# A change to a kernel

A Trainium2 kernel in raw Bass. Each change is traced through the code before it is run; then its result is given, and at the end why.

## The inputs

From the reference program:

~~~python
D_MODEL = 2048
BATCH = 1
SEQ = 256
DEPTH = 1
HEAD_DIM = 128
N_HEADS = D_MODEL // HEAD_DIM
MIX_W = N_HEADS * HEAD_DIM
A_HEADS = 3 * N_HEADS // 8
C_HEADS = N_HEADS // 4
B_HEADS = N_HEADS - A_HEADS - C_HEADS
A_W = A_HEADS * HEAD_DIM
B_W = B_HEADS * HEAD_DIM
C_W = C_HEADS * HEAD_DIM
DIL_PATTERNS = ((128, 1), (512, 4), (2048, 16))
BAND_BLK = 128
NSA_KV = 2
NSA_GROUP = B_HEADS // NSA_KV
KV_W = NSA_KV * HEAD_DIM
CMP_LEN = 32
CMP_STRIDE = 16
SLC_LEN = 64
SLC_TOPN = 8
NSA_WINDOW = 512
FORCE = 1e4
MOBA_BLK = 256
MOBA_TOPK = 3
GATHER_QBLK = 16
REL_BUCKETS = 32
REL_MAX_DIST = 1024
PEER_HEADS = 8
PEER_NKEYS = 128
PEER_EXPERTS = PEER_NKEYS * PEER_NKEYS
PEER_DQ = 256
PEER_TOPK = 16
PEER_TOKBLK = 128
PLE_DIM = 256
EPS = 1e-6
PROJ_SPLITS = (A_W, A_W, A_W, B_W, KV_W, KV_W, KV_W, KV_W, KV_W, KV_W, 3 * B_HEADS, C_W, C_W, C_W)
PROJ_COLS = sum(PROJ_SPLITS)
PROJ_BOUNDS = tuple(int(c) for c in np.cumsum(PROJ_SPLITS)[:-1])
_drawn_inputs = setup_inputs
def setup_inputs(seed: int = 0) -> dict:
    key = jax.random.key(seed)
    k = jax.random.split(key, 20)
    f32 = jnp.float32
    def nrm(kk, shape, scale):
        return jax.random.normal(kk, shape, f32) * scale
    return {
        'x': nrm(k[0], (BATCH, SEQ, D_MODEL), 1.0),
        'p': nrm(k[1], (DEPTH, BATCH, SEQ, PLE_DIM), 1.0),
        'ln_mix': 1.0 + nrm(k[2], (DEPTH, D_MODEL), 0.02),
        'w_in': nrm(k[3], (DEPTH, D_MODEL, PROJ_COLS), D_MODEL ** -0.5),
        'cmp_wk': nrm(k[4], (DEPTH, CMP_LEN, HEAD_DIM, HEAD_DIM), (CMP_LEN * HEAD_DIM) ** -0.5),
        'cmp_wv': nrm(k[5], (DEPTH, CMP_LEN, HEAD_DIM, HEAD_DIM), (CMP_LEN * HEAD_DIM) ** -0.5),
        'cmp_pos': nrm(k[6], (DEPTH, CMP_LEN, HEAD_DIM), 0.1),
        'out_norm': 1.0 + nrm(k[7], (DEPTH, MIX_W), 0.02),
        'w_out': nrm(k[8], (DEPTH, MIX_W, D_MODEL), MIX_W ** -0.5),
        'rel_bias': nrm(k[9], (REL_BUCKETS, N_HEADS), 0.5),
        'ln_ffn': 1.0 + nrm(k[10], (DEPTH, D_MODEL), 0.02),
        'peer_wq': nrm(k[11], (DEPTH, D_MODEL, PEER_HEADS * PEER_DQ), D_MODEL ** -0.5),
        'peer_keys': nrm(k[12], (DEPTH, PEER_HEADS, 2, PEER_NKEYS, PEER_DQ // 2), (PEER_DQ // 2) ** -0.5),
        'peer_u': nrm(k[13], (DEPTH, PEER_EXPERTS, D_MODEL), D_MODEL ** -0.5),
        'peer_v': nrm(k[14], (DEPTH, PEER_EXPERTS, D_MODEL), PEER_HEADS ** -0.5),
        'ln_ple': 1.0 + nrm(k[15], (DEPTH, D_MODEL), 0.02),
        'ple_gate': nrm(k[16], (DEPTH, D_MODEL, D_MODEL), D_MODEL ** -0.5),
        'ple_proj': nrm(k[17], (DEPTH, PLE_DIM, D_MODEL), PLE_DIM ** -0.5),
        'ln_final': 1.0 + nrm(k[18], (D_MODEL,), 0.02),
    }
def setup_inputs(seed=0):
    import zlib
    import numpy as np
    out = dict(_drawn_inputs(seed))
    spreads = {}
    factors = {'out_norm': 2.83, 'ln_ffn': 8.617, 'ln_ple': 64.0, 'ln_final': 8.126}
    for name, (base, spread) in spreads.items():
        noise = np.random.default_rng([zlib.crc32(name.encode()), seed]).standard_normal(out[name].shape)
        drawn = base * np.exp(spread * noise) if base else spread * noise
        out[name] = __import__('jax').numpy.asarray(drawn.astype(out[name].dtype))
    for name, factor in factors.items():
        out[name] = (out[name] * factor).astype(out[name].dtype)
    return out
~~~

## The kernel

This version passes the check below. Parts that the changes do not touch are left out, as marked.

~~~python
import math
import numpy as np
import concourse.bass as bass
from concourse import mybir
SEQ, D, HD = 256, 2048, 128
P = 128
TT = SEQ // P
KT = D // P
A_H, B_H, C_H, KV = 6, 6, 4, 2
NH = A_H + B_H + C_H
GROUP = B_H // KV
GATES = 3 * B_H
CMP_LEN, CMP_STRIDE = 32, 16
NCMP = (SEQ - CMP_LEN) // CMP_STRIDE + 1
NCMP0 = (P - CMP_LEN) // CMP_STRIDE + 1
PEER_H, NKEYS, TOPK = 8, 128, 16
PLE = 256
BUCKETS, MAX_DIST = 32, 1024
EPS = 1e-6
# ... lines 20 to 28 left out
UNITS = VCC + C_H
GATE_COL = QC * P
V_UNITS = [*range(VA, VA + A_H), *range(VS, VS + KV), *range(VW, VW + KV), *range(VCC, VCC + C_H)]
CHUNK_K, CHUNK_C = 8, 256
RING = 4
GRING = 8
SLOTS = PEER_H * TOPK
QUARTERS = 4
VCOL = D // QUARTERS
VBLK = QUARTERS - 1
VRING = 4
VROWS = 8
VBODY = 8
TOKB = 4
# ... lines 43 to 71 left out
class Steps:
    def __init__(self, eng, sem):
        self.eng, self.sem, self.n, self.base = eng, sem, 0, 0
    def did(self, ins):
        ins.then_inc(self.sem, 1)
        self.n += 1
    def wait(self):
        self.eng.wait_ge(self.sem, self.base + self.n)
    def wait_apart(self):
        self.wait()
        self.eng.nop(nofuse=True)
    def enter(self, turn, per_turn):
        self.before, self.per_turn = self.n, per_turn
# ... lines 85 to 88 left out
def build(nc, x, p, ln_mix, w_in, cmp_wk, cmp_wv, cmp_pos, out_norm, w_out, rel_bias, ln_ffn, peer_wq,
          peer_keys, peer_u, peer_v, ln_ple, ple_gate, ple_proj, ln_final, table, out):
    fp32, f32r, i32, u32 = mybir.dt.float32, mybir.dt.float32r, mybir.dt.int32, mybir.dt.uint32
    ALU, ACT, AX = mybir.AluOpType, mybir.ActivationFunctionType, mybir.AxisListType
    base = -(-nc.sbuf_base // 64) * 64
    size = {fp32: 4, f32r: 4, i32: 4, u32: 4}
    def at(name, offset, shape, dt=fp32):
        return nc.alloc_sbuf_tensor_at(name, shape, dt, offset=base + offset)
    def placer(start):
        cursor = [start]
        def place(name, shape, dt=fp32):
            o = cursor[0]
            cursor[0] += -(-int(np.prod(shape[1:])) * size[dt] // 32) * 32
            return at(name, o, shape, dt)
        return place, cursor
    KB = 1024
    hres = at("hres", 0, [P, TT, D])
    xn = at("xn", 16 * KB, [P, TT, D])
    gain = at("gain", 32 * KB, [P, D])
    bias = at("bias", 16 * KB, [P, NH, RLEN])
    raw = [at(f"raw{r}", (40 + 8 * r) * KB, [P, CHUNK_K, CHUNK_C]) for r in range(RING)]
    whi = [at(f"whi{b}", (72 + 8 * b) * KB, [P, CHUNK_K, CHUNK_C], f32r) for b in range(2)]
    wlo = [at(f"wlo{b}", (88 + 8 * b) * KB, [P, CHUNK_K, CHUNK_C], f32r) for b in range(2)]
    xthi = at("xthi", 104 * KB, [P, KT, SEQ], f32r)
    xtlo = at("xtlo", 120 * KB, [P, KT, SEQ], f32r)
# ... lines 114 to 141 left out
    hot2 = [[at(f"hot2_{t}_{b}", o_spread[t] + 2 * (HOTS[t] + b) * KB, [P, TOKB, NKEYS]) for b in range(HOTS[t])]
            for t in range(TT)]
    vraw = [at(f"vraw{r}", (176 + 6 * r) * KB, [P, VBLK * VCOL]) for r in range(VRING)]
    vlo = [at(f"vlo{r}", (176 + 6 * r) * KB, [P, VBLK * VCOL], f32r) for r in range(VRING)]
    vhi = [at(f"vhi{b}", (160 + 6 * b) * KB, [P, VBLK * VCOL], f32r) for b in range(2)]
    chi = [at(f"chi{b}", (172 + b) * KB, [P, TT, P], f32r) for b in range(2)]
# ... lines 148 to 153 stand in the diff
    xcmp = place("xcmp", [P, 2, CMP_LEN, KV, NCMP])
    kct = place("kct", [P, KV, NCMP])
    wg = place("wg", [P, KT, GATES])
    wghi = place("wghi", [P, KT, GATES], f32r)
    wglo = place("wglo", [P, KT, GATES], f32r)
# ... lines 159 to 164 left out
    place, cursor = placer(184 * KB)
    s1 = place("s1", [P, 2, NKEYS])
    s2 = place("s2", [P, 2, NKEYS])
    cand = place("cand", [P, TOPK, TOPK])
    cand2 = place("cand2", [P, TOPK, TOPK])
    pick = place("pick", [P, 2, TOPK, TOPK])
    assert cursor[0] <= 190 * KB
    place, cursor = placer(200 * KB)
    ident = place("ident", [P, P])
# ... lines 174 to 179 stand in the diff
    post = place("post", [P, CMP_LEN])
    ongt = place("ongt", [P, NH])
    valid = place("valid", [P, 1])
    ssq = place("ssq", [P, TT])
    rstd = place("rstd", [P, TT])
    negmax = [place(f"negmax{b}", [P, TT]) for b in range(2)]
    zsum = [place(f"zsum{b}", [P, TT]) for b in range(2)]
# ... lines 187 to 194 left out
    picked = place("picked", [P, 2, TOPK])
    row4 = place("row4", [P, TOPK])
    nbest = place("nbest", [P, 1])
    iota = place("iota", [P, NKEYS])
    expert = [place(f"expert{b}", [P, TOPK], i32) for b in range(2)]
    gsum = [place(f"gsum{b}", [P, 1]) for b in range(2)]
# ... lines 201 to 206 stand in the diff
    SPREAD_BANK = [6, 7, 0, 1]
    banks = nc.alloc_psum_tensor("banks", [P, 8, 512], fp32)
    bank = [banks[:, b, :] for b in range(8)]
    X_BANKS = [(4, 8), (0, 4)]
    v_sum = [bank[TT * VBLK + tt] for tt in range(TT)]
    xps = [banks[:, a:b, :].rearrange("p b c -> p (b c)") for a, b in X_BANKS]
    rdram = nc.dram_tensor("bias_by_distance", (NH, P, RLEN), fp32, kind="Internal").ap()
    ppdram = nc.dram_tensor("p_projected", (P, TT, D), fp32, kind="Internal").ap()
    def sem(name):
        return nc.alloc_semaphore(name)
    dve_step, pool_step = sem("dve_step"), sem("pool_step")
    const_ready = sem("const_ready")
    x_in, small_in, keys_in = sem("x_in"), sem("small_in"), sem("keys_in")
# ... lines 220 to 227 stand in the diff
    tr_lo = {n: sem(f"{n}_xtlo") for n in norms[:3]}
    stages = ["in", "out", "wq", "gate"]
# ... lines 230 to 233 left out
    evac = {s: sem(f"{s}_evacuated") for s in stages}
    NG = {"in": UNITS * P // CHUNK_C, "out": D // CHUNK_C, "wq": D // CHUNK_C, "gate": D // CHUNK_C}
    TURNS_BEFORE = {s: sum(NG[t] // 2 for t in stages[:n]) for n, s in enumerate(stages)}
    small_tr, small_sb = sem("small_transposed"), sem("small_copied")
# ... lines 238 to 244 left out
    g_sq, g_sum, g_root, g_rstd = sem("group_squares"), sem("group_sums"), sem("group_root"), sem("group_rstd")
# ... lines 246 to 248 left out
    s1_ready, s1_read, chosen, unpacked = sem("step_scores"), sem("step_scores_read"), sem("experts_chosen"), sem("choices_unpacked")
    pick_step, nbest_ready, x_copied = sem("pick_step"), sem("nbest_ready"), sem("x_in_psum")
# ... lines 251 to 257 stand in the diff
    hot2_ready, idx4_ready = sem("tile1_one_hots"), sem("indices_of_four_tokens")
    spread_mm, spread_sb = [[sem(f"{n}{t}") for t in range(TT)] for n in ("spread_products", "spread_copied")]
    v_landed = [sem(f"v_landed{r}") for r in range(VRING)]
# ... lines 261 to 270 stand in the diff
    OVER_QUERIES = (136 - 96) // 8
    NC_ = len(CALLS)
    CMP_STEP, CMP_PARTS = 4, 4
    HEAD_ORD = {}
    for c, call in enumerate(CALLS):
# ... lines 276 to 291 left out
    V_TURNS = NKEYS // VBODY
# ... lines 293 to 295 left out
    with block:
        @block.sync
        def _(sp):
            for tt in range(TT):
                sp.dma_start(hres[:, tt, :], x[0, tt * P:(tt + 1) * P, :]).then_inc(x_in, 16)
            sp.dma_start(gain[:, :], ln_mix[0:1, :].partition_broadcast(P)).then_inc(gain_in, 16)
            def stream(stage, ngroups, first_group, gap, after=None):
                w = weights_of(stage)
                cols = ngroups * CHUNK_C
                c0 = first_group * CHUNK_C + gap
                view = w[0, :, c0:c0 + cols].rearrange("(h k q) c -> q h k c", q=P, k=CHUNK_K)
                def turn(i, peeled):
                    for r in range(RING):
                        if not peeled:
                            sp.wait_ge(lo_ready[stage], (first_group // 2 + i) * RING + r - RING + 1)
# ... lines 311 to 323 stand in the diff
                    turn(i, False)
            sp.dma_start(wg[:, :, :], w_in[0, :, GATE_COL:GATE_COL + GATES].rearrange("(k q) c -> q k c", q=P))\
# ... lines 326 to 328 left out
            sp.wait_ge(mm_done["in"], 2 * NG["in"])
            sp.wait_ge(gate_mm, 1)
            for w, sb in ((cmp_wk, wcmp[0]), (cmp_wv, wcmp[1])):
                sp.dma_start(sb[:, :, :], w[0].rearrange("l d e -> d l e")).then_inc(wcmp_in, 16)
            stream("out", NG["out"], 0, 0, after="in")
            sp.wait_ge(s_biased, 2 * NC_)
            sp.dma_start(gain[:, :], ln_ffn[0:1, :].partition_broadcast(P)).then_inc(gain_in, 16)
            sp.wait_ge(y_lo, 4)
            sp.dma_start(keys[:, :, :], peer_keys[0].rearrange("h c k d -> k (h c) d")).then_inc(keys_in, 16)
            stream("wq", NG["wq"], 0, 0, after="out")
            sp.wait_ge(norm_done["ffn"], 4 * TT)
            sp.wait_ge(lo_ready["wq"], 2 * NG["wq"] - 2)
            sp.dma_start(ptile[:, :, :], p[0, 0].rearrange("(t q) c -> q t c", q=P)).then_inc(p_in, 16)
            sp.dma_start(pproj[:, :, :], ple_proj[0].rearrange("(k q) c -> q k c", q=P)).then_inc(pproj_in, 16)
            sp.wait_ge(pp_sb, 8)
            sp.dma_start(ppdram, pp_made[:, :, :]).then_inc(pp_out, 16)
            sp.wait_ge(routed, PEER_STEPS)
            sp.wait_ge(spread_sb[0], SPREADS)
            vview = peer_v[0].rearrange("(c q) d -> q c d", q=P)
            def v_load(c, r):
                sp.dma_start(vraw[r % VRING][:, :], vview[:, bass.ds(c, 1), 0:VBLK * VCOL]
                             .rearrange("q o d -> q (o d)")).then_inc(v_landed[r % VRING], 16)
            for c in range(VBODY):
                if c >= VRING:
                    sp.wait_ge(v_lo_mm, c - VRING + 1)
                v_load(c, c)
            with sp.Fori(1, V_TURNS) as i:
# ... lines 356 to 370 stand in the diff
        def _(pool):
            pool.memset(ident[:, :], 0.0).then_inc(pool_step, 1)
            pool.memset(valid[:, :], 1.0).then_inc(pool_step, 1)
            pool.memset(ones[:, :], 1.0).then_inc(const_ready, 1)
            pool.iota(iota[:, :], [[1, NKEYS]], base=0, channel_multiplier=0,
                      allow_small_or_imprecise_dtypes=True).then_inc(const_ready, 1)
            pool.wait_ge(pool_step, 2)
            pool.affine_select(out=ident[:, :], in_=ident[:, :], compare_op=ALU.not_equal, fill=1.0, base=0,
                               pattern=[[-1, P]], channel_multiplier=1).then_inc(const_ready, 1)
            pool.affine_select(out=valid[:, :], in_=valid[:, :], compare_op=ALU.is_ge, fill=0.0,
                               base=-(CMP_LEN - 1), pattern=[[0, 1]], channel_multiplier=1).then_inc(const_ready, 1)
            pool.dma_start(tabl[:, NH:], table[:, NH:]).then_inc(small_in, 16)
            pool.dma_start(tabl[BUCKETS:, 0:NH], table[BUCKETS:, 0:NH]).then_inc(small_in, 16)
# ... lines 384 to 389 stand in the diff
                    .then_inc(lo_ready[stage], 1)
            split_first_lo("in")
            pool.wait_ge(r_sb, 1)
            pool.dma_start(rdram, rvec[:, None, :].broadcast_to([NH, P, RLEN])).then_inc(r_out, 16)
            pool.wait_ge(r_out, 16)
            pool.wait_ge(tr_lo["mix"], 8)
            pool.wait_ge(tr_hi["mix"], 8)
# ... lines 397 to 401 left out
            pool.wait_ge(evac["in"], VC // 2 + 1)
            pool.wait_ge(small_sb, 2)
# ... lines 404 to 479 left out
            def v_fetch(i, half, first=False):
# ... lines 481 to 483 left out
                pool.tensor_copy(idx[:, :, :], by_tile[:, :, bass.ds(c0, count)]).then_inc(vidx_ready, 1)
                pool.wait_ge(vidx_ready, 2 * i + half + 1)
                pool.nop(nofuse=True)
                for j in range(TT * count):
                    if not first:
                        pool.wait_ge(v_used, TT * c0 + j - VROWS + 1)
# ... lines 490 to 496 stand in the diff
                if not peeled:
                    pool.wait_ge(spread_mm[1], 4 * i + m - 3)
                if not (peeled and m == 0):
                    pool.wait_ge(hot1_ready, TOKB * n)
                pool.tensor_copy(idx4[:, :], tsl[1][:, 0, bass.ds((4 * i + m) * TOKB, TOKB)]).then_inc(idx4_ready, 1)
# ... lines 502 to 511 left out
                    even_first_hots(i, m, False)
            v_fetch(0, 0, first=True)
            v_fetch(0, 1)
# ... lines 515 to 521 stand in the diff
                act.activation(xn[:, 0, :], hres[:, 0, :], ACT.Square, accum_out=ssq[:, 0:1]).then_inc(norm_sq[name], 1)
                act.wait_ge(norm_root[name], 1)
                act.activation(rstd[:, :], ssq[:, :], ACT.Sqrt).then_inc(norm_root[name], 1)
            def take_hi(name):
                for b in range(8):
                    tt, kb = b // 4, b % 4
                    act.wait_ge(tr_done[name], b + 1)
                    act.copy(xthi[:, 4 * kb:4 * kb + 4, tt * P:(tt + 1) * P],
                             bank[2 + b % 4][:, :].rearrange("p (a t) -> p a t", a=4)).then_inc(tr_hi[name], 1)
            def split_hi(stage, turn, r, peeled):
                act.wait_ge(landed[r], 16 * (TURNS_BEFORE[stage] + turn + 1))
                if not (peeled and r < 2):
                    act.wait_ge(mm_done[stage], RING * turn + r - 1)
                act.copy(whi[r % 2][:, :, :], raw[r][:, :, :]).then_inc(hi_ready[stage], 1)
            def run(stage, take, presplit=0, beside_first=None, beside=None, after_splits=None):
                def turn(i, peeled, last=False):
                    if not peeled or presplit < 1:
                        split_hi(stage, i, 0, peeled)
                    if not peeled and take:
                        take(2 * i - 1, 1)
                    if not peeled or presplit < 2:
                        split_hi(stage, i, 1, peeled)
                    if peeled and beside_first:
                        beside_first()
                    if last and beside:
                        beside()
                    split_hi(stage, i, 2, peeled)
                    if take:
                        take(2 * i, 0)
                    split_hi(stage, i, 3, peeled)
                turns = NG[stage] // 2
                turn(0, True)
                with act.Fori(1, turns - 1) as i:
                    turn(i, False)
                turn(turns - 1, False, last=True)
                if after_splits:
                    after_splits()
                if take:
                    take(2 * turns - 1, 1)
# ... lines 561 to 576 left out
            def exps(c):
# ... lines 578 to 582 left out
                for tt, cols in ((0, slice(0, w0)), (1, slice(w0, w))):
                    act.activation(pb[c % 3][:, cols], sc[c % 2][:, cols], ACT.Exp, bias=negmax[c % 2][:, tt:tt + 1],
                                   accum_out=zsum[c % 2][:, tt:tt + 1]).then_inc(s_prob, 1)
# ... lines 586 to 682 left out
            def tile0_hots(q, m, peeled):
# ... lines 684 to 696 left out
                for a in range(TOKB):
                    act.activation(h[1][:, a, :], h[1][:, a, :], ACT.Copy,
                                   scale=tsl[0][:, 2, bass.ds(TOKB * q + a, 1)]).then_inc(hot_ready, 1)
# ... lines 700 to 729 left out
            def v_halves(i, r, peeled=False):
                c = VBODY * i + r
                if not (peeled and r < 2):
                    act.wait_ge(v_lo_mm, c - 1)
                act.copy(chi[r % 2][:, :, :], spread[:, :, bass.ds(c, 1), :].rearrange("p a o t -> p a (o t)"))\
                    .then_inc(chi_ready, 1)
                act.wait_ge(v_landed[r % VRING], 16 * (VBODY // VRING * i + r // VRING + 1))
                if not (peeled and r < 2):
                    act.wait_ge(v_hi_mm, c - 1)
                act.copy(vhi[r % 2][:, :], vraw[r % VRING][:, :]).then_inc(vhi_ready, 1)
            for r in range(VBODY):
                v_halves(0, r, True)
            with act.Fori(1, V_TURNS) as i:
                for r in range(VBODY):
                    v_halves(i, r)
# ... lines 745 to 763 stand in the diff
            def norm_scale(name, turn):
                dve.scalar_tensor_tensor(out=xn[:, 1, :], in0=hres[:, 1, :], scalar=1.0, in1=hres[:, 1, :],
                                         op0=ALU.mult, op1=ALU.mult, accum_out=ssq[:, 1:2]).then_inc(norm_sq[name], 1)
                dve.wait_ge(norm_sq[name], TT)
                dve.tensor_scalar(ssq[:, :], ssq[:, :], 1.0 / D, EPS, ALU.mult, ALU.add)\
                    .then_inc(norm_root[name], 1)
                dve.wait_ge(norm_root[name], 2)
                st.did(dve.reciprocal(rstd[:, :], rstd[:, :]))
                dve.wait_ge(gain_in, 16 * (turn + 1))
                st.wait()
            def norm_piece(name, b):
                tt, cols = b // 4, slice(b % 4 * 512, (b % 4 + 1) * 512)
                dve.scalar_tensor_tensor(out=xn[:, tt, cols], in0=hres[:, tt, cols], scalar=rstd[:, tt:tt + 1],
                                         in1=gain[:, cols], op0=ALU.mult, op1=ALU.mult).then_inc(norm_done[name], 1)
# ... lines 778 to 783 left out
            def norm_and_split(name, turn):
                norm_scale(name, turn)
                for b in range(4):
                    norm_piece(name, b)
                for b in range(4):
                    norm_piece(name, 4 + b)
                    take_lo(name, b)
                for b in range(4, 8):
                    take_lo(name, b)
            def run(stage, take, first_split=False, beside_first=None, beside=None):
                def split_lo(i, r):
                    dve.wait_ge(hi_ready[stage], RING * i + r + 1)
                    dve.tensor_tensor(wlo[r % 2][:, :, :], raw[r][:, :, :], whi[r % 2][:, :, :].bitcast(fp32),
                                      ALU.subtract).then_inc(lo_ready[stage], 1)
                def turn(i, peeled, last=False):
                    if not (peeled and first_split):
                        split_lo(i, 0)
                    if not peeled and take:
                        take(2 * i - 1, 1)
                    if peeled and first_split:
                        dve.wait_ge(lo_ready[stage], 1)
                    split_lo(i, 1)
                    if last and beside:
                        beside()
                    if peeled and beside_first:
                        beside_first()
                    split_lo(i, 2)
                    if take:
                        take(2 * i, 0)
                    split_lo(i, 3)
                turns = NG[stage] // 2
                turn(0, True)
                with dve.Fori(1, turns - 1) as i:
                    turn(i, False)
                turn(turns - 1, False, last=True)
                if take:
                    take(2 * turns - 1, 1)
# ... lines 821 to 829 stand in the diff
                dve.tensor_tensor(wglo[:, :, :], wg[:, :, :], wghi[:, :, :].bitcast(fp32), ALU.subtract)\
                    .then_inc(gate_lo, 1)
            run("in", None, first_split=True, beside_first=small_copies)
# ... lines 833 to 859 left out
            def scaled_identity(c):
                _, _, _, _, _, kind, gate, _, _ = CALLS[c]
# ... lines 862 to 898 left out
            for s in range(NC_ + 1):
# ... lines 900 to 916 left out
                for n in range(2):
# ... lines 918 to 922 left out
                    half = (a + b) // 2
# ... lines 924 to 938 left out
            def add_mixer(group, parity):
                dve.wait_ge(mm_done["out"], 2 * group + 2)
                cols = bass.ds(group * CHUNK_C, CHUNK_C)
# ... lines 942 to 1070 left out
            dve.wait_ge(spread_sb[1], SPREADS)
            for tt in range(TT):
                dve.tensor_copy(v_sum[tt][:, :], hres[:, tt, VBLK * VCOL:D]).then_inc(v_sums_set, 1)
# ... lines 1074 to 1080 stand in the diff
                                         scalar=slot_coef[:, bass.ds(VBODY * i + r + tt * SLOTS, 1)],
                                         in1=v_sum[tt][:, :], op0=ALU.mult, op1=ALU.add).then_inc(v_used, 1)
            def v_lows(i, r, peeled=False):
                c = VBODY * i + r
# ... lines 1085 to 1087 left out
                dve.tensor_tensor(clo[r % 2][:, :, :], spread[:, :, bass.ds(c, 1), :].rearrange("p a o t -> p a (o t)"),
                                  chi[r % 2][:, :, :].bitcast(fp32), ALU.subtract).then_inc(clo_ready, 1)
                use_v_row(i, r, 0, peeled)
                dve.wait_ge(vhi_ready, c + 1)
                dve.tensor_tensor(vlo[r % VRING][:, :], vraw[r % VRING][:, :], vhi[r % 2][:, :].bitcast(fp32),
                                  ALU.subtract).then_inc(vlo_ready, 1)
                use_v_row(i, r, 1, peeled)
            for r in range(VBODY):
                v_lows(0, r, True)
# ... lines 1097 to 1113 stand in the diff
                st.wait()
                dve.tensor_tensor(hres[:, :, cols], hres[:, :, cols], g, ALU.add).then_inc(ple_added, 1)
            def run_gate():
                stage = "gate"
                def split_lo(i, r):
                    dve.wait_ge(hi_ready[stage], RING * i + r + 1)
                    dve.tensor_tensor(wlo[r % 2][:, :, :], raw[r][:, :, :], whi[r % 2][:, :, :].bitcast(fp32),
# ... lines 1121 to 1126 stand in the diff
                with dve.Fori(1, NG[stage] // 2) as i:
                    st.enter(i - 1, 2)
                    split_lo(i, 0)
# ... lines 1130 to 1132 left out
                    add_ple(2 * i, 0)
                    split_lo(i, 3)
                st.leave(NG[stage] // 2 - 1)
# ... lines 1136 to 1145 stand in the diff
                for b in range(8):
                    tt, kb = b // 4, b % 4
                    pe.wait_ge(norm_done[name], b + 1)
                    if b >= 4:
                        pe.wait_ge(tr_lo[name], b - 3)
                    for a in range(4):
                        k = 4 * kb + a
                        last = pe.transpose(bank[2 + b % 4][:, a * P:(a + 1) * P], xn[:, tt, k * P:(k + 1) * P],
                                            ident[:, :])
                    last.then_inc(tr_done[name], 1)
            def chunk(stage, i, r, peeled):
# ... lines 1157 to 1166 stand in the diff
                        stop = r % 2 == 1 and k == CHUNK_K - 1
                        hi, lo = whi[r % 2], wlo[r % 2]
                        dst = acc[:, u * SEQ:(u + 1) * SEQ]
                        if feature_major:
                            parts = [(hi[:, k, cols], xthi[:, kk, :]), (hi[:, k, cols], xtlo[:, kk, :]),
# ... lines 1172 to 1175 left out
                        for n, (a, b) in enumerate(parts):
                            last = pe.matmul(dst, a, b, start=start and n == 0, stop=stop and n == 2,
                                             skip_group_check=True)
                last.then_inc(mm_done[stage], 1)
            def run(stage, before_last=None):
                for r in range(RING):
                    chunk(stage, 0, r, True)
                with pe.Fori(1, NG[stage] // 2 - 1) as i:
                    for r in range(RING):
                        chunk(stage, i, r, False)
                if before_last:
                    before_last()
                for r in range(RING):
# ... lines 1189 to 1197 stand in the diff
            pe.wait_ge(gate_lo, 1)
            pe.wait_ge(r_sb, 1)
            for k in range(KT):
                for n, (a, b) in enumerate([(wghi, xthi), (wghi, xtlo), (wglo, xthi)]):
                    last = pe.matmul(bank[7][0:GATES, 0:SEQ], a[:, k, :], b[:, k, :],
                                     start=k == 0 and n == 0, stop=k == KT - 1 and n == 2)
            last.then_inc(gate_mm, 1)
            pe.wait_ge(evac["in"], NG["in"])
# ... lines 1206 to 1253 left out
            def values(c):
                _, _, v, _, h, kind, _, first, final = CALLS[c]
# ... lines 1256 to 1262 left out
                if kind == "full":
                    pe.matmul(dst[:, 0:SEQ], pr[:, v, 0:P], pt[:, 0:SEQ], start=first, stop=False,
                              skip_group_check=True)
                    last = pe.matmul(dst[:, P:SEQ], pr[:, v, P:SEQ], pt[:, SEQ:RLEN], start=False, stop=final,
                                     skip_group_check=True)
                else:
                    pe.matmul(dst[:, 0:P], vcm[0:NCMP0, v, :], pt[0:NCMP0, 0:P], start=False, stop=False,
                              skip_group_check=True)
                    last = pe.matmul(dst[:, P:SEQ], vcm[0:NCMP, v, :], pt[0:NCMP, P:SEQ], start=False, stop=final,
                                     skip_group_check=True)
# ... lines 1273 to 1361 left out
            def transpose_slots(tt):
                pe.wait_ge(coef_ready, (tt + 1) * PEER_H)
                cols = slice(tt * SLOTS, (tt + 1) * SLOTS)
# ... lines 1365 to 1389 left out
            def v_products(i, r, first=False, final=False):
                c = VBODY * i + r
                pe.wait_ge(vhi_ready, c + 1)
                for x in (chi[r % 2], clo[r % 2]):
                    if x is clo[r % 2]:
                        pe.wait_ge(clo_ready, c + 1)
                    for tt in range(TT):
                        for b in range(VBLK):
                            last = pe.matmul(bank[tt * VBLK + b][:, :], x[:, tt, :],
                                             vhi[r % 2][:, b * VCOL:(b + 1) * VCOL],
                                             start=first and x is chi[0], stop=False, skip_group_check=True)
                last.then_inc(v_hi_mm, 1)
                pe.wait_ge(vlo_ready, c + 1)
                for tt in range(TT):
                    for b in range(VBLK):
                        last = pe.matmul(bank[tt * VBLK + b][:, :], chi[r % 2][:, tt, :],
                                         vlo[r % VRING][:, b * VCOL:(b + 1) * VCOL], start=False, stop=final,
                                         skip_group_check=True)
                last.then_inc(v_lo_mm, 1)
            pe.wait_ge(spread_sb[1], SPREADS)
            for r in range(VBODY):
                v_products(0, r, first=r == 0)
# ... lines 1412 to 1421 stand in the diff
def kernel(**inputs):
    import concourse.bacc as bacc
    from concourse.bass_utils import run_bass_kernel_spmd as run
# ... lines 1425 to 1436 left out
~~~

## The check

Each version is built for the chip and then run in the instruction-level simulator with its race detector on. The run must end, and the outputs must be finite and agree with the reference within bounds. A version can fail by a data race, a semaphore race, a deadlock, NaN or inf, wrong values, a read of memory that it has not written, or a refusal by the build. The simulator fills memory that was never written with NaN and refuses most reads of bytes that still belong to an earlier tile.

## Change 1, to the kernel above

~~~diff
--- before.py
+++ after.py
@@ -148,6 +148,7 @@
     clo = [at(f"clo{b}", (174 + b) * KB, [P, TT, P], f32r) for b in range(2)]
     vrow = [at(f"vrow{r}", (16 + 2 * r) * KB, [P, VCOL]) for r in range(VROWS)]
     pp = at("pp", 136 * KB, [P, TT, D])
+    squares = at("squares", 160 * KB, [P, D])
     sig = [at(f"sig{b}", (152 + 2 * b) * KB, [P, TT * CHUNK_C]) for b in range(2)]
     place, cursor = placer(184 * KB)
     vct = place("vct", [P, KV, NCMP])
@@ -174,6 +175,7 @@
     ones = place("ones", [P, P])
     posn = at("posn", 200 * KB + 1024, [CMP_LEN, HD])
     ongn = at("ongn", 200 * KB + 1536, [NH, HD])
+    gainn = at("gainn", 200 * KB + 2048, [2 * KT, HD])
     slot_idx = place("slot_idx", [P, 2, TT * SLOTS])
     slot_row = place("slot_row", [P, TT * SLOTS], i32)
     slot_coef = place("slot_coef", [P, TT * SLOTS])
@@ -201,6 +203,8 @@
     gexp = [place(f"gexp{b}", [P, TOPK]) for b in range(2)]
     dots = [place(f"dots{b}", [P, TOPK]) for b in range(2)]
     gel = [place(f"gel{b}", [P, TOPK]) for b in range(2)]
+    gaint = place("gaint", [P, 2, KT])
+    ssqs = place("ssqs", [P, TT, D // CHUNK_C])
     idx4 = place("idx4", [P, TOKB])
     vidx = [place(f"vidx{r}", [P, TT, VBODY // 2], i32) for r in range(2)]
     assert base + cursor[0] <= nc.sbuf_usable_end, (base + cursor[0], nc.sbuf_usable_end)
@@ -220,8 +224,8 @@
     wg_in, wcmp_in, pproj_in = sem("wg_in"), sem("wcmp_in"), sem("pproj_in")
     gain_in = sem("gain_in")
     norms = ["mix", "ffn", "ple", "fin"]
-    norm_sq = {n: sem(f"{n}_squared") for n in norms}
-    norm_root = {n: sem(f"{n}_root") for n in norms}
+    norm_sq = {n: sem(f"{n}_squared") for n in norms[:3]}
+    norm_root = {n: sem(f"{n}_root") for n in norms[:3]}
     norm_done = {n: sem(f"{n}_normed") for n in norms}
     tr_done = {n: sem(f"{n}_transposed") for n in norms[:3]}
     tr_hi = {n: sem(f"{n}_xthi") for n in norms[:3]}
@@ -251,7 +255,6 @@
     fetched = [sem(f"rows_fetched{r}") for r in range(GRING)]
     eaten = sem("rows_used")
     gelu_ready, peer_done = sem("gelu_ready"), sem("peer_done")
-    tile0_done, tile1_done = sem("tile0_sums_added"), sem("tile1_sums_added")
     tsl_mm, tsl_sb = [[sem(f"{n}{t}") for t in range(TT)] for n in ("slots_transposed", "slots_copied")]
     hot_dist, hot_unit = sem("hot_distances"), sem("hot_units")
     hot_ready, hot1_ready = sem("tile0_one_hots"), sem("tile1_even_first_one_hots")
@@ -261,10 +264,14 @@
     chi_ready, clo_ready, vhi_ready, vlo_ready = sem("chi_ready"), sem("clo_ready"), sem("vhi_ready"), sem("vlo_ready")
     v_hi_mm, v_lo_mm, v_sums_set = sem("v_hi_products"), sem("v_lo_products"), sem("v_sums_set")
     vidx_ready, v_used = sem("vidx_ready"), sem("v_rows_used")
-    v_fetched = [sem(f"v_rows_fetched{r}") for r in range(VROWS)]
+    U_FETCHES = PEER_H * TT * TOPK // GRING
     coef_ready, pp_out, pp_in, p_in = sem("coef_ready"), sem("pp_out"), sem("pp_in"), sem("p_in")
     pt2_mm, pt2_sb, pp_mm, pp_sb = sem("p_transposed"), sem("p_copied"), sem("pp_mm"), sem("pp_sb")
     ple_added, out_sem = sem("ple_added"), sem("out_written")
+    fin_root, v_final, sums_added = sem("final_root"), sem("v_last_products"), sem("v_sums_added")
+    ple_sq, gained, fin_done = sem("ple_squares"), sem("gain_applied"), [sem(f"final_half{h}") for h in range(2)]
+    T_BLOCKS = (3, 2, 1, 0)
+    T_BANKS = [(6, 7), (2, 5)]
     CALLS = calls()
     SCORE_ORDER = list(enumerate((0, 1, 4, 5, 2, 3, 6, 7)))
     EARLY_SCORES, LATE_SCORES = SCORE_ORDER[:4], SCORE_ORDER[4:]
@@ -311,13 +318,17 @@
                         elif after:
                             sp.wait_ge(lo_ready[after], 2 * NG[after] - RING + r + 1)
                         col = (2 * i + r // 2) * CHUNK_C
-                        sp.dma_start(raw[r][:, :, :], view[:, r % 2, :, bass.ds(col, CHUNK_C)])\
+                        half = (r + 1) % 2 if stage == "gate" else r % 2
+                        if stage == "gate" and not peeled:
+                            sp.nop(nofuse=True)
+                        sp.dma_start(raw[r][:, :, :], view[:, half, :, bass.ds(col, CHUNK_C)])\
                             .then_inc(landed[r], 16)
                 start = 0
                 if first_group == 0:
                     turn(0, True)
                     start = 1
                 if stage == "gate":
+                    sp.wait_ge(clo_ready, NKEYS)
                     sp.wait_ge(pp_out, 16)
                     sp.dma_start(pp[:, :, :], ppdram).then_inc(pp_in, 16)
                 with sp.Fori(start, ngroups // 2) as i:
@@ -356,15 +367,13 @@
                 for r in range(VBODY):
                     sp.wait_ge(v_lo_mm, VBODY * i + r - VRING + 1)
                     v_load(VBODY * i + r, r)
-            sp.wait_ge(clo_ready, NKEYS)
-            sp.dma_start(gain[:, :], ln_ple[0:1, :].partition_broadcast(P)).then_inc(gain_in, 16)
+            sp.wait_ge(clo_ready, NKEYS - VRING)
             stream("gate", NG["gate"], 0, 0)
-            sp.wait_ge(norm_done["ple"], 4 * TT)
             sp.dma_start(gain[:, :], ln_final[None, :].partition_broadcast(P)).then_inc(gain_in, 16)
-            for tt in range(TT):
-                for half in range(2):
+            for half in range(2):
+                for tt in range(TT):
                     cols = slice(half * D // 2, (half + 1) * D // 2)
-                    sp.wait_ge(norm_done["fin"], 4 * tt + 2 * (half + 1))
+                    sp.wait_ge(fin_done[half], (tt + 1) * (half + 1))
                     sp.dma_start(out[0, tt * P:(tt + 1) * P, cols], xn[:, tt, cols]).then_inc(out_sem, 16)
             sp.wait_ge(out_sem, 16 * 2 * TT)
         @block.gpsimd
@@ -384,6 +393,8 @@
             pool.dma_start(tabl[0:BUCKETS, 0:NH], rel_bias).then_inc(small_in, 16)
             pool.dma_start(posn[:, :], cmp_pos[0]).then_inc(small_in, 16)
             pool.dma_start(ongn[:, :], out_norm[0].rearrange("(h d) -> h d", d=HD)).then_inc(small_in, 16)
+            for n, g in enumerate((ln_ffn, ln_ple)):
+                pool.dma_start(gainn[n * KT:(n + 1) * KT, :], g[0].rearrange("(k q) -> k q", q=P)).then_inc(small_in, 16)
             def split_first_lo(stage):
                 pool.wait_ge(hi_ready[stage], 1)
                 pool.tensor_tensor(wlo[0][:, :, :], raw[0][:, :, :], whi[0][:, :, :].bitcast(fp32), ALU.subtract)\
@@ -490,7 +501,7 @@
                         pool.nop(nofuse=True)
                     pool.indirect_dma_start(vrow[j][:, :], None, quarters,
                                             bass.IndirectOffsetOnAxis(ap=idx[:, j % TT, j // TT:j // TT + 1], axis=0))\
-                        .then_inc(v_fetched[j], 16)
+                        .then_inc(fetched[j], 16)
             pool.wait_ge(eaten, PEER_STEPS * TOPK)
             def even_first_hots(i, m, peeled):
                 n = 2 * i + m // 2
@@ -515,7 +526,14 @@
             with pool.Fori(1, V_TURNS) as i:
                 v_fetch(i, 0)
                 v_fetch(i, 1)
+            pool.wait_ge(clo_ready, NKEYS)
             split_first_lo("gate")
+            pool.wait_ge(gain_in, 48)
+            for g in range(NG["gate"] - 1):
+                pool.wait_ge(ple_added, g + 1)
+                cols = slice(g * CHUNK_C, (g + 1) * CHUNK_C)
+                pool.tensor_tensor(xn[:, :, cols], hres[:, :, cols],
+                                   gain[:, None, cols].broadcast_to([P, TT, CHUNK_C]), ALU.mult).then_inc(gained, 1)
         @block.scalar
         def _(act):
             def norm_sums(name):
@@ -745,19 +763,50 @@
             for tt in range(TT):
                 act.wait_ge(v_used, TT * SLOTS - TT + tt + 1)
                 act.copy(hres[:, tt, VBLK * VCOL:D], v_sum[tt][:, :]).then_inc(peer_done, 1)
-            act.wait_ge(tile0_done, VBLK)
-            act.wait_ge(peer_done, TT)
-            norm_sums("ple")
-            split_hi("gate", 0, 0, True)
-            take_hi("ple")
+            act.wait_ge(clo_ready, NKEYS)
+            for r in range(2):
+                split_hi("gate", 0, r, True)
+            act.wait_ge(small_sb, 3)
+            for n, blk in enumerate(T_BLOCKS):
+                for j in range(2):
+                    act.wait_ge(tr_done["ple"], 2 * n + j + 1)
+                    for u in range(2):
+                        k = 4 * blk + 2 * j + u
+                        act.activation(xthi[:, k, :], bank[T_BANKS[n % 2][j]][:, u * SEQ:(u + 1) * SEQ], ACT.Copy,
+                                       scale=gaint[:, 1, k:k + 1]).then_inc(tr_hi["ple"], 1)
+            act.wait_ge(sums_added, TT * VBLK)
+            for tt in range(TT):
+                act.activation(squares[:, :], hres[:, tt, :], ACT.Square, accum_out=ssq[:, tt:tt + 1])\
+                    .then_inc(norm_sq["ple"], 1)
+            act.wait_ge(norm_root["ple"], 1)
+            act.activation(rstd[:, :], ssq[:, :], ACT.Sqrt).then_inc(norm_root["ple"], 1)
+            act.wait_ge(norm_done["ple"], 1)
+            def group_squares(group):
+                cols = bass.ds(group * CHUNK_C, CHUNK_C)
+                for tt in range(TT):
+                    act.activation(squares[:, tt * CHUNK_C:(tt + 1) * CHUNK_C], hres[:, tt, cols], ACT.Square,
+                                   accum_out=ssqs[:, tt, bass.ds(group, 1)]).then_inc(ple_sq, 1)
             def sigmoid_out(group, parity):
                 act.wait_ge(mm_done["gate"], 2 * group + 2)
-                if not (isinstance(group, int) and group == 0):
+                first = isinstance(group, int) and group == 0
+                if not first:
                     act.wait_ge(ple_added, group)
-                act.activation(sig[parity][:, :], bank[parity][:, :], ACT.Sigmoid).then_inc(evac["gate"], 1)
-            run("gate", sigmoid_out, presplit=1)
+                for tt in range(TT):
+                    cols = slice(tt * CHUNK_C, (tt + 1) * CHUNK_C)
+                    act.activation(sig[parity][:, cols], bank[parity][:, cols], ACT.Sigmoid, scale=rstd[:, tt:tt + 1])\
+                        .then_inc(evac["gate"], 1)
+                if not first:
+                    group_squares(group - 1)
+            run("gate", sigmoid_out, presplit=2)
+            act.activation(squares[:, 0:1], ones[:, 0:1], ACT.Sqrt)
             act.wait_ge(ple_added, NG["gate"])
-            norm_sums("fin")
+            group_squares(NG["gate"] - 1)
+            act.wait_ge(fin_root, 1)
+            act.activation(rstd[:, :], ssq[:, :], ACT.Sqrt).then_inc(fin_root, 1)
+            act.wait_ge(norm_done["fin"], 1)
+            act.wait_ge(gained, NG["gate"] - 1)
+            for tt in range(TT):
+                act.mul(xn[:, tt, 0:D // 2], xn[:, tt, 0:D // 2], rstd[:, tt:tt + 1]).then_inc(fin_done[0], 1)
         @block.vector
         def _(dve):
             st = Steps(dve, dve_step)
@@ -821,9 +870,11 @@
             dve.wait_ge(x_in, 32)
             norm_and_split("mix", 0)
             def small_copies():
-                dve.wait_ge(small_tr, 2)
+                dve.wait_ge(small_tr, 3)
                 dve.tensor_copy(post[:, :], bank[6][:, 0:CMP_LEN]).then_inc(small_sb, 1)
                 dve.tensor_copy(ongt[:, :], bank[6][:, CMP_LEN:CMP_LEN + NH]).then_inc(small_sb, 1)
+                dve.tensor_copy(gaint[:, :, :], bank[6][:, CMP_LEN + NH:CMP_LEN + NH + 2 * KT]
+                                .rearrange("p (n k) -> p n k", n=2)).then_inc(small_sb, 1)
                 dve.wait_ge(r_mm, 1)
                 dve.tensor_copy(rvec[:, :], bank[7][0:NH, 0:RLEN]).then_inc(r_sb, 1)
                 dve.wait_ge(gate_hi, 1)
@@ -1074,7 +1125,7 @@
             dve.wait_ge(v_sums_set, TT)
             def use_v_row(i, r, tt, peeled):
                 n = TT * r + tt
-                dve.wait_ge(v_fetched[n % VROWS], 16 * (TT * VBODY // VROWS * i + n // VROWS + 1))
+                dve.wait_ge(fetched[n % VROWS], 16 * (U_FETCHES + TT * VBODY // VROWS * i + n // VROWS + 1))
                 if not (peeled and r == 0):
                     dve.wait_ge(v_used, TT * VBODY * i + n - TT + 1)
                 dve.scalar_tensor_tensor(out=v_sum[tt][:, :], in0=vrow[n % VROWS][:, :],
@@ -1097,17 +1148,27 @@
             with dve.Fori(1, V_TURNS) as i:
                 for r in range(VBODY):
                     v_lows(i, r)
-            dve.wait_ge(v_lo_mm, NKEYS)
-            for tt, done in enumerate((tile0_done, tile1_done)):
-                for b in range(VBLK):
+            for n, b in enumerate(reversed(range(VBLK))):
+                for tt in range(TT):
+                    dve.wait_ge(v_final, TT * n + tt + 1)
                     cols = hres[:, tt, b * VCOL:(b + 1) * VCOL]
-                    dve.tensor_tensor(cols, cols, bank[tt * VBLK + b][:, :], ALU.add).then_inc(done, 1)
-            dve.wait_ge(tile0_done, VBLK)
-            dve.wait_ge(tile1_done, VBLK)
-            dve.wait_ge(peer_done, TT)
-            norm_and_split("ple", 2)
+                    dve.tensor_tensor(cols, cols, bank[tt * VBLK + b][:, :], ALU.add).then_inc(sums_added, 1)
+            dve.wait_ge(small_sb, 3)
+            for n, blk in enumerate(T_BLOCKS):
+                for j in range(2):
+                    for u in range(2):
+                        k = 4 * blk + 2 * j + u
+                        dve.wait_ge(tr_hi["ple"], 4 * n + 2 * j + u + 1)
+                        dve.scalar_tensor_tensor(out=xtlo[:, k, :], in0=bank[T_BANKS[n % 2][j]][:, u * SEQ:(u + 1) * SEQ],
+                                                 scalar=gaint[:, 1, k:k + 1], in1=xthi[:, k, :].bitcast(fp32),
+                                                 op0=ALU.mult, op1=ALU.subtract).then_inc(tr_lo["ple"], 1)
+            def ple_root():
+                dve.wait_ge(norm_sq["ple"], TT)
+                dve.tensor_scalar(ssq[:, :], ssq[:, :], 1.0 / D, EPS, ALU.mult, ALU.add).then_inc(norm_root["ple"], 1)
+                dve.wait_ge(norm_root["ple"], 2)
+                dve.reciprocal(rstd[:, :], rstd[:, :]).then_inc(norm_done["ple"], 1)
             def add_ple(group, parity):
-                dve.wait_ge(evac["gate"], group + 1)
+                dve.wait_ge(evac["gate"], TT * group + TT)
                 cols = bass.ds(group * CHUNK_C, CHUNK_C)
                 g = sig[parity][:, :].rearrange("p (t c) -> p t c", t=TT)
                 st.did(dve.tensor_tensor(g, g, pp[:, :, cols], ALU.mult))
@@ -1121,6 +1182,7 @@
                                       ALU.subtract).then_inc(lo_ready[stage], 1)
                 dve.wait_ge(lo_ready[stage], 1)
                 split_lo(0, 1)
+                ple_root()
                 split_lo(0, 2)
                 add_ple(0, 0)
                 split_lo(0, 3)
@@ -1136,10 +1198,20 @@
                 add_ple(NG[stage] - 1, 1)
             dve.wait_ge(pp_in, 16)
             run_gate()
-            dve.wait_ge(ple_added, NG["gate"])
-            norm_scale("fin", 3)
-            for b in range(8):
-                norm_piece("fin", b)
+            dve.wait_ge(ple_sq, TT * NG["gate"])
+            st.did(dve.tensor_reduce(ssq[:, :], ssqs[:, :, :], AX.X, ALU.add))
+            st.wait()
+            dve.tensor_scalar(ssq[:, :], ssq[:, :], 1.0 / D, EPS, ALU.mult, ALU.add).then_inc(fin_root, 1)
+            dve.wait_ge(fin_root, 2)
+            dve.reciprocal(rstd[:, :], rstd[:, :]).then_inc(norm_done["fin"], 1)
+            dve.wait_ge(norm_done["fin"], 1)
+            dve.wait_ge(gained, NG["gate"] - 1)
+            for tt in range(TT):
+                early, late = slice(D // 2, D - CHUNK_C), slice(D - CHUNK_C, D)
+                dve.scalar_tensor_tensor(out=xn[:, tt, late], in0=hres[:, tt, late], scalar=rstd[:, tt:tt + 1],
+                                         in1=gain[:, late], op0=ALU.mult, op1=ALU.mult).then_inc(fin_done[1], 1)
+                dve.tensor_scalar(xn[:, tt, early], xn[:, tt, early], rstd[:, tt:tt + 1], None, ALU.mult)\
+                    .then_inc(fin_done[1], 1)
         @block.tensor
         def _(pe):
             def transposes(name):
@@ -1157,10 +1229,12 @@
                 feature_major = stage in ("in", "wq")
                 acc = bank[r // 2]
                 pe.wait_ge(lo_ready[stage], RING * i + r + 1)
+                if stage == "gate" and peeled and r == 1:
+                    pe.wait_ge(tr_lo["ple"], KT)
                 if r % 2 == 0 and not peeled:
                     pe.wait_ge(evac[stage], 2 * i + r // 2 - 1)
                 for k in range(CHUNK_K):
-                    kk = (r % 2) * CHUNK_K + k
+                    kk = ((r + 1) % 2 if stage == "gate" else r % 2) * CHUNK_K + k
                     for u in range(2):
                         cols = slice(u * P, (u + 1) * P)
                         start = r % 2 == 0 and k == 0 and u == 0
@@ -1189,9 +1263,11 @@
                     chunk(stage, NG[stage] // 2 - 1, r, False)
             pe.wait_ge(const_ready, 4)
             transposes("mix")
-            pe.wait_ge(small_in, 80)
+            pe.wait_ge(small_in, 112)
             pe.transpose(bank[6][:, 0:CMP_LEN], posn[:, :], ident[0:CMP_LEN, 0:CMP_LEN]).then_inc(small_tr, 1)
             pe.transpose(bank[6][:, CMP_LEN:CMP_LEN + NH], ongn[:, :], ident[0:NH, 0:NH]).then_inc(small_tr, 1)
+            pe.transpose(bank[6][:, CMP_LEN + NH:CMP_LEN + NH + 2 * KT], gainn[:, :], ident[0:2 * KT, 0:2 * KT])\
+                .then_inc(small_tr, 1)
             pe.matmul(bank[7][0:NH, 0:RLEN], tabl[:, 0:NH], tabl[:, NH:], start=True, stop=True).then_inc(r_mm, 1)
             pe.wait_ge(tr_lo["mix"], 8)
             run("in")
@@ -1412,10 +1488,35 @@
             with pe.Fori(1, V_TURNS - 1) as i:
                 for r in range(VBODY):
                     v_products(i, r)
-            for r in range(VBODY):
-                v_products(V_TURNS - 1, r, final=r == VBODY - 1)
-            transposes("ple")
-            pe.wait_ge(tr_lo["ple"], 8)
+            for r in range(VBODY - 1):
+                v_products(V_TURNS - 1, r)
+            pe.wait_ge(vhi_ready, NKEYS)
+            pe.wait_ge(clo_ready, NKEYS)
+            pe.wait_ge(vlo_ready, NKEYS)
+            r = VBODY - 1
+            for b in reversed(range(VBLK)):
+                cols = slice(b * VCOL, (b + 1) * VCOL)
+                for tt in range(TT):
+                    for n, (x, v) in enumerate(((chi, vhi[r % 2]), (clo, vhi[r % 2]), (chi, vlo[r % VRING]))):
+                        last = pe.matmul(bank[tt * VBLK + b][:, :], x[r % 2][:, tt, :], v[:, cols], start=False,
+                                         stop=n == 2, skip_group_check=True)
+                    last.then_inc(v_final, 1)
+            for n, blk in enumerate(T_BLOCKS):
+                if n == 0:
+                    pe.wait_ge(peer_done, TT)
+                else:
+                    pe.wait_ge(sums_added, TT * n)
+                if n >= 2:
+                    pe.wait_ge(tr_lo["ple"], 4 * (n - 1))
+                for j in range(2):
+                    for u in range(2):
+                        k = 4 * blk + 2 * j + u
+                        for tt in range(TT):
+                            last = pe.transpose(bank[T_BANKS[n % 2][j]][:, u * SEQ + tt * P:u * SEQ + (tt + 1) * P],
+                                                hres[:, tt, k * P:(k + 1) * P], ident[:, :])
+                    last.then_inc(tr_done["ple"], 1)
+            pe.wait_ge(sums_added, TT * VBLK)
+            pe.wait_ge(tr_lo["ple"], KT // 2)
             run("gate")
 NAMES = ["x", "p", "ln_mix", "w_in", "cmp_wk", "cmp_wv", "cmp_pos", "out_norm", "w_out", "rel_bias", "ln_ffn",
          "peer_wq", "peer_keys", "peer_u", "peer_v", "ln_ple", "ple_gate", "ple_proj", "ln_final"]
~~~

### Trace

1. Hunks in order.
- `squares` [P, D] fp32 at 160 KB (to 168 KB); `gainn` at 200 KB + 2048, 32 rows; `gaint`, `ssqs` placed at the end.
- `norm_sq`/`norm_root` lose "fin"; `tile0_done`, `tile1_done`, `v_fetched` go; `U_FETCHES`, `fin_root`, `v_final`, `sums_added`, `ple_sq`, `gained`, `fin_done`, `T_BLOCKS`, `T_BANKS` come.
- sync: gate halves swapped; `clo_ready` waits moved; the ln_ple load of `gain` removed; output order changed.
- gpsimd: two loads into `gainn`; v rows count on `fetched`; `gained` products.
- scalar: presplit 2, scaled copies into `xthi`, Square, scaled Sigmoid, `group_squares`, final scaling.
- vector: third small copy, `sums_added`, `xtlo`, `ple_root`, final norm.
- tensor: swapped halves, third small transpose, last v step split by bank, transposes of `hres`.

2. `gainn`. `ident` is [P, P] fp32, 512 bytes, at 200 KB; `ones` follows to 200 KB + 1024. `posn` is at +1024, `ongn` at +1536, `gainn` at +2048 to +2560. `slot_idx` is [P, 2, 256] fp32, 2048 bytes, placed from +1024 to +3072; so all three share its bytes, which are written in the PEER stage. Is the third transpose finished by then? `small_copies` waits `small_tr` 3 and the in stage precedes. Closed. `small_in`: the old count of 80 is five loads (two of table, rel_bias, posn, ongn); with two more, 112. It matches. Are there other `small_in` waiters? None are printed.

3. The small transpose. Input [32, 128], output `bank[6][:, 48:80]`: CMP_LEN+NH = 48, 2*KT = 32. Identity 32x32. The gain row n*KT+k, column q lands at gaint[q, n, k] = g[k*128+q]. This is right for a feature on partition q of block k. `pool.wait_ge(small_sb, 2)` still covers post and ongt only. The third increment on the same engine comes later; a wait of 2 is met by the first two, in order on one engine.

4. Space. `gaint` is 128 bytes and `ssqs` is 2*8*4 = 64 bytes, 192 more. The total is asserted against `sbuf_usable_end` and cannot be formed from the printed lines.

5. `gain_in` count. Loads: ln_mix 16, ln_ffn 32, ln_final 48. Pool waits 48. `norm_scale("ffn", 1)` presumably waits 32. Who read `gain` last? The ffn norm; the old wait `norm_done["ffn"]` 4*TT still stands in sync before `ptile`. But `gain` sits at 32–40 KB and `vrow` runs 16–32 KB, so they do not overlap. The final load comes after `stream("gate")`. Are there other users of 32–40 KB? Some placements are left out; formerly ln_ple loaded there at v end, which is no later.

6. `fetched` in place of `v_fetched`. U phase: PEER_H*TT*TOPK = 256 fetches over GRING 8 slots gives 32 each, U_FETCHES = 32. VROWS = 8 = GRING. First v wait: slot 0 at 16*33. PEER_STEPS is presumably 16, and `pool.wait_ge(eaten, PEER_STEPS * TOPK)` = 256 agrees with 256 fetches. In turn i, TT*VBODY/VROWS = 2 fetches per slot: n=0 gives 16*(32+2i+1), n=8 gives 16*(32+2i+2). `v_fetch` j runs 0..7 per half. Since `eaten` 256 passes before v fetches, all u counts have landed. Can two v fetches of one slot overlap? The second waits `v_used` of the first's row. Closed.

7. Sync at the gate start. `sp.wait_ge(clo_ready, NKEYS - VRING)` = 124, then turn(0, True) loads `raw[0..3]` at 40–72 KB. The v buffers other than `vrow` lie at 160–200 KB. What else is at 40–72 KB in the v phase? `spread` is read by the clo ops: [P, TT, NKEYS, P] fp32 takes 128 KB, and its offset is in left-out lines. `chi` at 172, `vhi` 160–172. A 128 KB `spread` lying below 160 KB would start at 32 KB or lower. If index c is a per-partition column, `spread[:, :, c, :]` has shape [P, TT, 1, P], so column c at tile tt is at tt*64 KB + c*512 bytes. Reads of c = 124..127 sit in the last 2 KB of each 64 KB tile. `hot2` begins at `o_spread[t]` + 2*HOTS KB, with `o_spread` a list per tile. The last columns of tile 0 would be at spread+62 KB..64 KB; with spread at 40 KB this is 102–104 KB, outside `raw` (40–72 KB). Tile 1's c=124..127 lie at 166–168 KB, colliding with `vhi`; so spread must start no later than 32 KB, and `vrow` ends at 32 KB while `gain` is 32–40. With spread at 32 KB: tile 0 spans 32–96, tile 1 96–160, and last columns 94–96 and 158–160 KB. `raw` 40–72 then covers tile 0 columns 16..79, all read before 124. That agrees with the design, including `chi`, which reads the same column before clo.

8. What does 124 guard? Column 79 of tile 0 is read by `chi` copies and by clo ops up to 80; `clo_ready` ≥ 124 means clo of columns 0..123 done, chi too. The values agree. And `whi`: 72–88 KB covers columns 80..111, written by scalar after `clo_ready` NKEYS; `wlo` 88–104 includes columns to 127, written by pool and vector after clo NKEYS (pool waits; the vector does it itself). `xthi` and `xtlo`, together 104–136, lie over part of tile 1 and are written after `clo_ready` 128. `pp` 136–152 is loaded after clo_ready 128. `sig` 152–156. Column 127 of tile 1 is at 159.5 KB. `squares` 160–168 overlays `vhi[0]` (160–166) and `vhi[1]` (166–172).

9. `squares` against `vhi`: readers are PE v products and the vector's vlo subtraction. First write follows `sums_added` 6, which follows all `v_final`. Closed. `xn` at 16–32 KB overlaps `vrow`; pool's first write to `xn` follows `ple_added` 1, which follows all `v_used`. `gain` at 32–40 KB, if `spread` starts there, is loaded only after the gate stream. Closed.

10. Gate loads: `half = (r+1)%2`, raw 0 holds half 1 (k 8..15), raw 1 half 0. PE: kk = ((r+1)%2)*8+k agrees. `sp.nop(nofuse=True)` adds no hazard. `stream` closes with `Fori(start, 4)`.
A semaphore count: `lo_ready[stage]` wait i*4+r-3: unchanged.

11. pool `split_first_lo("gate")` waits hi_ready 1; scalar `split_hi("gate", 0, 0/1, True)` gives hi_ready 1, 2. The vector waits `lo_ready` 1 before split_lo(0,1). With presplit=2 run begins with split 2 peeled, waiting mm_done RING*0+2-1 = 1, the first chunk. Chunk r=0 needs lo_ready 1, from pool, and `tr_lo` 8 (KT//2). Chunk 1 needs lo_ready 2 and tr_lo 16. The `wlo[0]` rewrite by split_lo(0,2) is ordered through hi_ready 3, which follows mm_done 1.

12. Last v step. chi waits: `vhi_ready` 128 follows chi 127 on scalar, in program order. chi's completion before `vhi`'s: both are scalar, strict FIFO, and the earlier v_products relied on the same semaphore; `clo_ready` 128 additionally implies chi read done. `v_lo_mm` now ends at 127: are there waits for 128? Scalar waits c-1 ≤ 126; sync at most VBODY*15+7-3 = 124; `v_hi_mm` c-1 = 126. Closed. 6 `v_final` increments: order b=2: tt 0, 1; b=1; b=0. Vector waits TT*n+tt+1, matching.

13. Transposes. T_BLOCKS: block 3 = columns 1536..2047, from `v_sum` through `peer_done` 2. Banks 6, 7 hold v_sum[0], v_sum[1]; peer_done means both were copied out. n=1: block 2, VCOL 512, b=2: `sums_added` 2; banks 2, 5 = tt 0 and 1 of b=2, both read out by then. n=2: block 1, sums_added 4, banks 6, 7 after tr_lo 4 (4*(2-1) = 4). That covers n=0's four k, so both readers finished since lo follows hi. n=3: tr_lo 8, banks 2, 5. The products for b=1, b=0 use banks 1, 4, 0, 3, so none clash.

14. Bank conflicts. Within bank T_BANKS[n][j], PE writes u=0,1 then signals once after both u; scalar reads k=2j+u after tr_done 2n+j+1. Scalar copies u=0, hi+1, then u=1 from the same bank, while the vector reads u=0 from this bank after tr_hi 4n+2j+1. Does scalar reading u=1 of bank 6 meet the vector reading u=0 of bank 6? The vector waits `tr_hi["ple"], 4*n+2*j+u+1`, only 1 for u=0. The scalar's next activation reads `bank[6][:, 256:512]` in the same bank × all quadrants, with nothing between. The Trainium skill (PSUM) states that ScalarE-read with VectorE-read on one bank × quadrant raises `PSUM_COLLISION`, disjoint columns included. Does anything on the scalar wait for `tr_lo`? The loop has only `tr_done`. Could the order be hidden? The vector first finishes six sums_added adds before it begins the xtlo loop; the scalar needs tr_done 1, which follows peer_done, so scalar may run ahead on n=0 and n=1. For n=2, PE waits tr_lo 4 and then n=2 tr_done; the vector goes through n=1 meanwhile. But for n=2, 3 overlap is possible. Nothing orders it.

15. Did the passing design avoid this elsewhere? In `take_hi` one copy covers a whole bank before the single tr_hi, so the vector enters only after scalar has left. In the `sigmoid_out` change, two activations read `bank[parity]`, and `add_ple` reads `sig` and not the bank, waiting for both increments; no conflict there. So step 14's split is a new kind of access. Whether the simulator's detector counts two reads in one bank as a conflict is not stated on any line; the chip does by the skill.

16. The rest. `ssq`: scalar Square accumulates from hres rows after sums_added 6, norm_sq 2, then vector's `ple_root` sits after split_lo(0,1). Scalar reaches `norm_done` 1 before run; vector split_lo(0,1) needs hi_ready 2, already given. No cycle. The vector's `tensor_scalar` on ssq increments norm_root to 1, sqrt to 2, reciprocal waits 2. Closed.

17. Math: transposed hres × gain without rstd, then Sigmoid scale=rstd per token row: rstd[tt] for token-major output `bank[parity]` columns tt*256. Right. The subtraction op: in0*scalar − xthi. Right. hres columns are updated in add_ple group g only after the transposes finished and mm_done; the Squares of hres by scalar also precede Sigmoid. Right.

18. group_squares(group-1) for group = 2i-1 etc. after wait ple_added group: group-1's add is done. ple_sq = 16. Two groups' `squares` writes follow in order on scalar. The unsemaphored Sqrt into `squares[:, 0:1]` overlaps only scalar writes. `tensor_reduce` [P,2,8]→[P,2]; later ssq by fin_root 1, sqrt 2. fin_done[0]: two scalar increments, sync waits 1, 2; fin_done[1]: vector, late then early per tt, waits 2, 4. The `gained` 7 covers columns up to 1792; early = 1024..1792, late = 1792..2048. Covered.

19. Weighing. Deadlock, values, space and counts show no fault. The one unclosed access is scalar and vector reading one PSUM bank with no order (steps 14–15). It is a read-read pair; whether the detector flags it decides. Reads do not race over data, and a race detector of memory accesses ordinarily wants a write; yet the bank rule of the chip includes reads. The overlap at n=2 or 3 has no ordering line. The other candidate, the early `raw` load against `spread`, rests on unprinted offsets but fits. The forecast leans narrowly to a pass, with B as the sole serious alternative; the riskiest access is the `raw` load at `clo_ready` 124, closed by `sp.wait_ge(clo_ready, NKEYS - VRING)` for all columns under it.

Verdict before the run: it passes the check (chance of passing: 56 in 100).

### Result

The version failed with a data race.

~~~text
PsumBankConflict: PSUM bank conflict (core 0): DVE READ(banks) and the earlier Activation READ(banks) both use PSUM bank 6, partitions 0-31, and nothing orders them: the earlier instruction is Activation instruction #1120 and engine DVE is only synchronized with Activation instructions through #1119.
Prior Instruction I-3864 : ACT Activation out=[dt.float32r@xthi_61_set+3328:[[4096, 128], [1, 256]]] in=[dt.float32@banks_set+3328:[[4096, 128], [1, 256]], 0, dt.float32@gaint_195_set+29:[[32, 128], [1, 1]], 0] func=ActivationFunctionType.Copy  update:S[ple_xthi]++1
Current Instruction I-6156 : DVE TensorScalarPtr wait:S[ple_xthi]>=1 out=[dt.float32r@xtlo_62_set+3072:[[4096, 128], [1, 256]]] in=[dt.float32@banks_set+3072:[[4096, 128], [1, 256]], dt.float32@gaint_195_set+28:[[32, 128], [1, 1]], dt.float32@xthi_61_set+3072:[[4096, 128], [1, 256]]] op0=AluOpType.mult reverse0=False op1=AluOpType.subtract reverse1=False apply_transpose=False is_tensor_scalar_addr=False is_scalar_tensor_tensor=True is_tensor_tensor_scan=False negate_second_output=False  update:S[ple_xtlo]++1
~~~

## Trying a fix

Step 14 found it: DVE I-6156 reads `banks_set+3072`, bank 6 with u=0, after `ple_xthi` >= 1, while Activation #1120 (I-3864) reads +3328, its u=1 half. The wait must count both halves in every bank, so drop u from its count.

~~~diff
--- before.py
+++ after.py
@@ -1159,5 +1159,5 @@
                     for u in range(2):
                         k = 4 * blk + 2 * j + u
-                        dve.wait_ge(tr_hi["ple"], 4 * n + 2 * j + u + 1)
+                        dve.wait_ge(tr_hi["ple"], 4 * n + 2 * j + 2)
                         dve.scalar_tensor_tensor(out=xtlo[:, k, :], in0=bank[T_BANKS[n % 2][j]][:, u * SEQ:(u + 1) * SEQ],
                                                  scalar=gaint[:, 1, k:k + 1], in1=xthi[:, k, :].bitcast(fp32),
~~~

Counts 2, 4, ..., 16 let DVE into a bank only after both ACT reads there. ACT waits only for `tr_done`, and PE reuses banks after `tr_lo` 4 or 8, which DVE can still reach, so no cycle. The unchanged `evac` wait now undercounts gate groups, but `lo_ready` follows `add_ple` and appears to order the bank reuse. Left-out lines and faults hidden by this early stop are the remaining risk. Chance of passing: 77 in 100.

The patched version failed with a data race.

~~~text
RaceCondition: Single-core race (core 0)
WRITE(squares_136) without proper synchronization with prior op WRITE(squares_136) which is Activation instruction #1135, but this WRITE is only synchronized with Activation instructions through #1126.
Prior Instruction I-3887 : ACT Activation wait:S[v_sums_added]>=6 out=[dt.float32@squares_136_set:[[2048, 128], [1, 2048]], dt.float32@ssq_166_set:[[2, 128], [1, 1]]] in=[dt.float32@hres_49_set:[[4096, 128], [1, 2048]], 0, 1, 0] func=ActivationFunctionType.Square  update:S[ple_squared]++1
Current Instruction I-3888 : ACT Activation out=[dt.float32@squares_136_set:[[2048, 128], [1, 2048]], dt.float32@ssq_166_set+1:[[2, 128], [1, 1]]] in=[dt.float32@hres_49_set+2048:[[4096, 128], [1, 2048]], 0, 1, 0] func=ActivationFunctionType.Square  update:S[ple_squared]++1
~~~

### A second try, on top of the first

The bank conflict no longer shows, and a fault it hid does. I-3888, the `tt` 1 Square, overwrites `squares` written by #1135 (I-3887, `tt` 0), but is synchronized only through #1126. Activation issue order does not count, and nothing between waits on `norm_sq`. The change's two-row loop over one scratch tile set it off, so row 1 must wait for `ple_squared` 1. The same slip recurs at the end: `group_squares(6)` writes columns 0 to 511, the unsignalled Sqrt writes column 0, then `group_squares(7)` writes 0 to 511; `ple_added` 8 follows only the last Sigmoid. Moving Sqrt to column D - 1 avoids both overlaps, and `ple_sq` 14 orders group 7. Earlier groups are ordered by `mm_done`, through `lo_ready` and a later `hi_ready`.

~~~diff
--- before.py
+++ after.py
@@ -777,4 +777,6 @@
             act.wait_ge(sums_added, TT * VBLK)
             for tt in range(TT):
+                if tt:
+                    act.wait_ge(norm_sq["ple"], tt)
                 act.activation(squares[:, :], hres[:, tt, :], ACT.Square, accum_out=ssq[:, tt:tt + 1])\
                     .then_inc(norm_sq["ple"], 1)
@@ -799,5 +801,6 @@
                     group_squares(group - 1)
             run("gate", sigmoid_out, presplit=2)
-            act.activation(squares[:, 0:1], ones[:, 0:1], ACT.Sqrt)
+            act.activation(squares[:, D - 1:D], ones[:, 0:1], ACT.Sqrt)
+            act.wait_ge(ple_sq, TT * (NG["gate"] - 1))
             act.wait_ge(ple_added, NG["gate"])
             group_squares(NG["gate"] - 1)
~~~

Row 1 now starts after `norm_sq` 1, and `norm_done` orders both full-row Squares before the group squares and the Sqrt. The count 14 comes from seven finished groups of two increments, all issued earlier, so it cannot deadlock; DVE still waits for 16. Column D - 1 lies outside the group squares. The remaining risk is another unordered access later in the gate or final norm, where some vector lines are left out. Chance of passing: 77 in 100.

The patched version passed the check.

The run bears out the first try's wait and the second try's three edits together; no run tested the moved Sqrt or the `ple_sq` wait alone, and the patched version was not run on a chip. Both reported faults are cured. The first try's `lo_ready` argument rests partly on left-out lines 1130 to 1132; PE's `evac[stage]` wait still counts one increment per gate group where Scalar raises `TT`, so that wait alone no longer orders the bank's reuse.

## Why change 1 failed

The PSUM page's rule decides the first fault: different engines may not use one bank and quadrant together, reads against reads and disjoint columns included. Before the change, the ple norm used `take_hi`, where one copy reads a whole bank before its single increment; the matching wait of `take_lo` is on left-out lines.

The second fault's rule is the check's: two Scalar writes to the same bytes of SBUF need a wait or an explicit drain between them; issue order is not enough. Before the change, the ple norm's `norm_sums` squared row 0 on Scalar into `xn`, while Vector's `norm_scale` squared row 1 into the other row, so the two squarings shared no output bytes. The squares tile is scratch that no printed line reads, so the order of these writes changes no output in the printed code: the second try satisfies the check's rule, while the first try removes the hazard of the bank.

A chip is exposed to the first fault too: that page measured ScalarE-read with VectorE-read raising `PSUM_COLLISION`, mostly with wrong data for the readers. Actual overlap in this kernel was not run; at the first block Vector may still be busy with its `sums_added` adds.

The trace in hindsight. Step 14 reached the very pair, bank and wait value, and step 15 rightly contrasted `take_hi`.

Step 19 then went wrong: "a race detector of memory accesses ordinarily wants a write" was assumed with no support. The measured read-read collision cited in step 14 pointed to a failure, and the printed waits showed no order, so the finding stood open and should have decided the forecast. Step 19 also named the early `raw` load as the riskiest access, just after calling the bank reads the one unclosed access, and it called that load closed on a `spread` offset that step 7 had only inferred.

Step 14's remark that Vector first finishes its adds affects timing only. Steps 14 and 19 placed the overlap wrongly at n=2 or 3 alone: the order is missing at every n.

Step 18 closed the writes of `squares` because they "follow in order on scalar" and the Sqrt "overlaps only scalar writes". The second run shows that issue order on Scalar does not satisfy the check. Steps 9 and 16 looked at that tile and its two Squares without asking about the second write over the first.

No step recounted PE's `evac[stage]` wait after the gate began to raise it `TT` times a group.

The patched version has neither the conflict of step 14 nor the unordered `squares` writes that steps 16 and 18 passed.

To carry over. When one whole-bank PSUM evacuation becomes several pieces that a second engine also reads, check that waits order each engine's reads against all of the other's in the same bank and quadrant, not just against those of the piece being read. Two unordered reads there by different engines count as a conflict. Check repeated writes to a scratch tile in SBUF too: under this check, issue order on one engine does not order them.
